# A change to a kernel

A Trainium2 kernel in raw Bass. Each change is traced through the code before it is run; then its result is given, and at the end why.

## The inputs

From the reference program:

~~~python
D_MODEL = 1024
BATCH = 1
SEQ = 512
DEPTH = 1
HEAD_DIM = 64
ATTN_GROUPS = ((128, 1), (512, 4), (2048, 16))
HEADS_PER_GROUP = 4
N_ATTN_HEADS = HEADS_PER_GROUP * len(ATTN_GROUPS)
ATTN_WIDTH = N_ATTN_HEADS * HEAD_DIM
BLK = 128
ROPE_THETA = 10000.0
SGU_CHUNK = 128
SGU_GROUPS = 12
SGU_GROUP_DIM = 64
SGU_WIDTH = SGU_GROUPS * SGU_GROUP_DIM
IN_WIDTH = 3 * ATTN_WIDTH + 2 * SGU_WIDTH + 2 * D_MODEL
SPLITS = (ATTN_WIDTH, 2 * ATTN_WIDTH, 3 * ATTN_WIDTH, 3 * ATTN_WIDTH + 2 * SGU_WIDTH, 3 * ATTN_WIDTH + 2 * SGU_WIDTH + D_MODEL)
N_EXPERTS = 32
TOP_K = 4
D_EXPERT = D_MODEL
SWIGLU_LIMIT = 7.0
SWIGLU_ALPHA = 1.702
MOE_BLOCK = 128
EPS = 1e-6
NEG_INF = -1e30
kernel_name = "hybrid_dilated_attn_sgu_moe"
_drawn_inputs = setup_inputs
def setup_inputs(seed: int = 0) -> dict:
    key = jax.random.key(seed)
    ks = jax.random.split(key, 20)
    f32 = jnp.float32
    nrm = lambda k, shape, scale: jax.random.normal(k, shape, f32) * scale
    x = jax.random.normal(ks[0], (BATCH, SEQ, D_MODEL), f32)
    offset = jax.random.randint(ks[1], (BATCH, 1), 0, 1024, dtype=jnp.int32)
    positions = offset + jnp.arange(SEQ, dtype=jnp.int32)[None, :]
    return {
        "x": x,
        "positions": positions,
        "norm1_g": 1.0 + nrm(ks[2], (DEPTH, D_MODEL), 0.02),
        "w_in": nrm(ks[3], (DEPTH, D_MODEL, IN_WIDTH), D_MODEL ** -0.5),
        "q_norm_g": 1.0 + nrm(ks[4], (DEPTH, HEAD_DIM), 0.02),
        "k_norm_g": 1.0 + nrm(ks[5], (DEPTH, HEAD_DIM), 0.02),
        "sgu_ln_g": 1.0 + nrm(ks[6], (DEPTH, SGU_WIDTH), 0.02),
        "sgu_ln_b": nrm(ks[7], (DEPTH, SGU_WIDTH), 0.02),
        "w_spatial": nrm(ks[8], (DEPTH, SGU_GROUPS, SGU_CHUNK, SGU_CHUNK), SGU_CHUNK ** -0.5),
        "b_spatial": 1.0 + nrm(ks[9], (DEPTH, SGU_GROUPS, SGU_CHUNK), 0.1),
        "w_branch_a": nrm(ks[10], (DEPTH, ATTN_WIDTH, D_MODEL), ATTN_WIDTH ** -0.5),
        "w_branch_b": nrm(ks[11], (DEPTH, SGU_WIDTH, D_MODEL), SGU_WIDTH ** -0.5),
        "w_out": nrm(ks[12], (DEPTH, D_MODEL, D_MODEL), D_MODEL ** -0.5),
        "norm2_g": 1.0 + nrm(ks[13], (DEPTH, D_MODEL), 0.02),
        "w_router": nrm(ks[14], (DEPTH, D_MODEL, N_EXPERTS), D_MODEL ** -0.5),
        "b_router": nrm(ks[15], (DEPTH, N_EXPERTS), 0.01),
        "w_gate_up": nrm(ks[16], (DEPTH, N_EXPERTS, D_MODEL, 2 * D_EXPERT), D_MODEL ** -0.5),
        "b_gate_up": nrm(ks[17], (DEPTH, N_EXPERTS, 2 * D_EXPERT), 0.01),
        "w_down": nrm(ks[18], (DEPTH, N_EXPERTS, D_EXPERT, D_MODEL), D_EXPERT ** -0.5),
        "b_down": nrm(ks[19], (DEPTH, N_EXPERTS, D_MODEL), 0.01),
    }
def setup_inputs(seed=0):
    import zlib
    import numpy as np
    out = dict(_drawn_inputs(seed))
    spreads = {}
    factors = {'q_norm_g': 5.157, 'k_norm_g': 7.281, 'b_gate_up': 8.0, 'b_down': 8.0, 'sgu_ln_b': 3.037}
    for name, (base, spread) in spreads.items():
        noise = np.random.default_rng([zlib.crc32(name.encode()), seed]).standard_normal(out[name].shape)
        drawn = base * np.exp(spread * noise) if base else spread * noise
        out[name] = __import__('jax').numpy.asarray(drawn.astype(out[name].dtype))
    for name, factor in factors.items():
        out[name] = (out[name] * factor).astype(out[name].dtype)
    return out
~~~

## The kernel

This version passes the check below. Parts that the changes do not touch are left out, as marked.

~~~python
from contextlib import ExitStack
import numpy as np
import concourse.bass as bass
from concourse import mybir
P = 128
F32 = mybir.dt.float32
I32 = mybir.dt.int32
U32 = mybir.dt.uint32
ALU = mybir.AluOpType
# ... lines 10 to 15 stand in the diff
class Steps:
    def __init__(self, eng, sem, before=0):
        self.eng, self.sem, self.before, self.n = eng, sem, before, 0
# ... lines 19 to 22 left out
def hybrid_layer(nc, x, positions, norm1_g, w_in, q_norm_g, k_norm_g, sgu_ln_g, sgu_ln_b, w_spatial,
                 b_spatial, w_branch_a, w_branch_b, w_out, norm2_g, w_router, b_router, w_gate_up,
                 b_gate_up, w_down, b_down, out):
    _, T, D = x.shape
    TT = T // P
    KD = D // P
    HD = q_norm_g.shape[1]
    HALF = HD // 2
    AW = w_branch_a.shape[1]
# ... lines 32 to 34 left out
    HPG = HEADS // GROUPS
    GW = HPG * HD
    SG = w_spatial.shape[1]
    SW = SG * HD
    E = w_router.shape[2]
    F = w_down.shape[2]
    KF = F // P
    TOPK = 4
    CW = 256
    PAIRS = D // CW
# ... lines 45 to 48 left out
    LIMIT, ALPHA = 7.0, 1.702
    COL_V = 3 * AW + SW
    COL_U = 3 * AW
    COL_GA = 3 * AW + 2 * SW
# ... lines 53 to 58 stand in the diff
        def sem(name):
            return ctx.enter_context(nc.semaphore(name))
        SLOT = 2 * F
        ring = sb("ring", [P, RING, SLOT])
        flat = ring[:, :, :].rearrange("p s n -> p (s n)")
        qk = flat[:, 0:2 * TT * AW].rearrange("p (k t n) -> p k t n", k=2, t=TT)
        at = 2 * TT * AW
# ... lines 66 to 78 left out
        work = sb("work", [P, 20480])
        o_x, o_h, o_qk, o_a, o_s = 0, 4096, 8192, 14336, 17408
        xs = work[:, o_x:o_x + TT * D].rearrange("p (t n) -> p t n", t=TT)
        hT = work[:, o_h:o_h + KD * T].rearrange("p (k t) -> p k t", k=KD)
        qkT = work[:, o_qk:o_qk + 12 * T].rearrange("p (k t) -> p k t", k=12)
        mergedT = work[:, o_qk:o_qk + KD * T].rearrange("p (k t) -> p k t", k=KD)
# ... lines 85 to 99 stand in the diff
        act = work[:, o_h + 3 * D:o_h + 4 * D].rearrange("p (k c) -> p k c", k=KF)
        sel = work[:, o_a + TT * D:o_a + TT * D + TT * P].rearrange("p (t c) -> p t c", t=TT)
        aux_at = o_a + TT * D + TT * P
        aux = work[:, aux_at:aux_at + TT * E * 2].rearrange("p (t e a) -> p t e a", t=TT, e=E)
        hot_at = aux_at + TT * E * 2
        hot = work[:, hot_at:hot_at + TT * TOPK * E].rearrange("p (t k e) -> p t k e", t=TT, k=TOPK)
        hotg_at = hot_at + TT * TOPK * E
        hotg = work[:, hotg_at:hotg_at + TT * TOPK * E].rearrange("p (t k e) -> p t k e", t=TT, k=TOPK)
        assert hotg_at + TT * TOPK * E <= 20480
# ... lines 109 to 115 stand in the diff
        wspT = sb("wspT", [P, SG, P])
        cos_t = sb("cos_t", [P, 8, HALF])
        sin_t = sb("sin_t", [P, 8, HALF])
# ... lines 119 to 125 stand in the diff
        bsp = sb("bsp", [P, SG])
        g1 = sb("g1", [P, KD])
        pos_i = sb("pos_i", [P, 8], I32)
# ... lines 129 to 133 left out
        mstat = sb("mstat", [P, 12, HPG])
        nmstat = sb("nmstat", [P, 12, HPG])
        lstat = sb("lstat", [P, 12, HPG])
# ... lines 137 to 143 stand in the diff
        idx = sb("idx", [P, 1], U32)
        scf = sc[:, :, :].rearrange("p a n -> p (a n)")
        lg = scf[:, 0:128].rearrange("p (t e) -> p t e", t=TT)
# ... lines 147 to 154 left out
        nblk = scf[:, 544:576]
        scan = scf[:, 576:576 + 96].rearrange("p (a n) -> p a n", a=2)
# ... lines 157 to 170 stand in the diff
        s_chunk = [sem(f"chunk_loaded{s}") for s in range(4)]
        consts = sem("consts_made")
# ... lines 173 to 191 left out
        out_done, out_read = sem("out_done"), sem("out_read")
# ... lines 193 to 198 left out
        s_slot = [sem(f"slot_loaded{s}") for s in range(RING)]
        slot_used = sem("slot_used")
# ... lines 201 to 209 stand in the diff
        smalls = [
            (pos_i[:, 0:4], pos.rearrange("(j p) -> p j", p=P)),
            (pos_i[:, 4:8], pos.rearrange("(p j) -> p j", p=P)),
            (g1[:, :], norm1_g[0].rearrange("(k p) -> p k", p=P)),
            (qkg[:, 0, :], q_norm_g[0].partition_broadcast(P)),
            (qkg[:, 1, :], k_norm_g[0].partition_broadcast(P)),
# ... lines 216 to 229 stand in the diff
            return [u % 4 - 1, u % 4] if 0 < u < 4 else [u % 4]
        def unit_width(u):
# ... lines 232 to 264 left out
        def _(sp):
            for t in range(TT):
                sp.dma_start(xs[:, t, :], x[0, t * P:(t + 1) * P, :]).then_inc(s_x, 16)
            last = {}
            for n in range(CHUNKS):
                w, c, k = chunk_src(n)
                s = chunk_slot(n)
                if s in last:
                    sp.wait_ge(*chunk_used(last[s]))
                last[s] = n
                sp.dma_start(stream[s][:, 0:k * CW].rearrange("p (k n) -> p k n", k=k),
# ... lines 276 to 281 stand in the diff
                if s < KD:
                    return ring[:, s, :], gate_up[s * P:(s + 1) * P, :]
# ... lines 284 to 286 left out
            for s in range(RING):
                if s >= KD:
# ... lines 289 to 295 stand in the diff
            items = sp.value_load(meta_i[0:1, 3 * MI:3 * MI + 1], min_val=E, max_val=E + 15)
            with sp.Fori(1, items) as i:
                e = sp.value_load(meta_i[0:1, bass.ds(i, 1)], min_val=0, max_val=E - 1)
                gu = w_gate_up[0, bass.ds(e, 1)].rearrange("e k n -> (e k) n")
# ... lines 300 to 306 stand in the diff
                        sp.wait_ge(slot_used, (i - 1) * (RING - 2) + s + 1 - (s > KD - 1))
                    sp.dma_start(*slot_copy(s, gu, dn)).then_inc(s_slot[s], 16)
            sp.wait_ge(y_added, items * 16)
            sp.dma_start(out[0], y_acc[0:T, :]).then_inc(out_stored, 16)
            sp.wait_ge(out_stored, 16)
        @block.gpsimd
        def _(pool):
            step = Steps(pool, pool_step)
            pool.sem_inc(rows_free, 1)
            pool.sem_inc(merged, 1)
            step(pool.memset(ident[:, :], 0.0))
            pool.affine_select(out=ident[:, :], in_=ident[:, :], compare_op=ALU.not_equal, fill=1.0, base=0,
                               pattern=[[-1, P]], channel_multiplier=1).then_inc(consts, 1)
            step(pool.memset(ones[:, :], 1.0))
            pool.affine_select(out=upper[:, :], in_=ones[:, :], compare_op=ALU.is_gt, fill=0.0, base=0,
                               pattern=[[1, P]], channel_multiplier=-1)
# ... lines 323 to 326 left out
            pool.affine_select(out=wsp_raw, in_=wsp_raw, compare_op=ALU.is_ge, fill=0.0, base=0,
                               pattern=[[0, SG], [-1, P]], channel_multiplier=1).then_inc(consts, 1)
            step(pool.memset(band[:, :], 0.0))
            step(pool.affine_select(out=band[:, :], in_=band[:, :], compare_op=ALU.is_ge, fill=NEG, base=P,
                                    pattern=[[-1, 2 * P]], channel_multiplier=1))
            step(pool.affine_select(out=band[:, :], in_=band[:, :], compare_op=ALU.is_ge, fill=NEG, base=0,
                                    pattern=[[1, 2 * P]], channel_multiplier=-1))
            pool.iota(dist, pattern=[[-1, P]], base=T, channel_multiplier=1)
            pool.iota(iota_e[:, :], pattern=[[1, E]], base=0, channel_multiplier=0,
# ... lines 336 to 341 stand in the diff
            pool.affine_select(out=pick[:, :, :].rearrange("p i (a d) -> p i a d", a=2),
                               in_=pick[:, :, :].rearrange("p i (a d) -> p i a d", a=2),
                               compare_op=ALU.is_equal, fill=0.0, base=0,
                               pattern=[[-1, 2], [-2, 2], [0, HD]], channel_multiplier=1).then_inc(consts, 1)
            for kind in range(2):
                for t in range(TT):
                    pool.wait_ge(scaled, kind * TT + t + 1)
                    v = qk[:, kind, t, :].rearrange("p (h d) -> p h d", d=HD)
                    pool.tensor_tensor(v, v, qkg[:, kind, :].unsqueeze(1).to_broadcast([P, HEADS, HD]),
                                       ALU.mult).then_inc(gained, 1)
            for t in range(TT):
                pool.wait_ge(ln_scaled, t + 1)
                step(pool.tensor_tensor(ztok[:, t, :], ztok[:, t, :], lnb[:, 0, :], ALU.mult))
                pool.tensor_tensor(ztok[:, t, :], ztok[:, t, :], lnb[:, 1, :], ALU.add).then_inc(ln_done, 1)
            with pool.Fori(0, PAIRS) as i:
                for jj in range(2):
                    pool.wait_ge(part_b, 2 * i + jj + 1)
                    m = mergedT[:, bass.ds(2 * i + jj, 1), :].rearrange("p a t -> p (a t)")
                    pool.tensor_tensor(m, m, pt[:, jj * T:jj * T + T], ALU.add).then_inc(merged, 1)
# ... lines 361 to 376 stand in the diff
        def _(ae):
            ae.sem_inc(yrow_ready, 1)
            for dst, src in smalls:
                ae.dma_start(dst, src, allow_slow_non_contiguous=True).then_inc(s_small, 16)
# ... lines 381 to 389 left out
            for b in range(SETUP):
                ae.wait_ge(setup_t, b + 1)
                src = bank[:, 4 + b % 4, :]
# ... lines 393 to 400 left out
            ae.sem_inc(proj_read, 2)
            for kind in range(3):
                for g in range(GROUPS):
                    for t in range(TT):
                        n = kind * 12 + g * TT + t
                        ae.wait_ge(proj_done, n + 1)
                        dst = (qk[:, kind] if kind < 2 else vtok)[:, t, g * GW:(g + 1) * GW]
                        ae.copy(dst, bank[:, n % 2, 0:CW]).then_inc(proj_read, 1)
# ... lines 409 to 424 left out
            for s in range(SLOTS):
# ... lines 426 to 429 left out
                if s < 24:
                    ae.wait_ge(proj_done, 36 + s + 1)
                    c, t = divmod(s, TT)
                    dst = ztok if c < 3 else utok
# ... lines 434 to 444 left out
            for a in range(2):
                for g in range(GROUPS):
                    ae.wait_ge(ml_t, 3 * a + g + 1)
                    src, dst = bank[0:HPG, 2 + 3 * a + g, :], mlrow[:, a, g, :]
                    if g > 0:
                        dst = dst.rearrange("p (m s) -> p s m", s=4)
                        src = src.rearrange("p (s m) -> p s m", s=4)
                    ae.copy(dst, src).then_inc(ml_e, 1)
            ae.wait_ge(gexp_in, 1)
            ae.activation(wrow, wrow, ACT.Exp, scale=SCALE).then_inc(gexp, 1)
            for k in range(KA):
                ae.wait_ge(sgu_t, k + 1)
                ae.copy(sguT[:, k, :], bank[:, 2 + k, :]).then_inc(sgu_e, 1)
            ae.sem_inc(gate_read, 4)
            with ae.Fori(0, PAIRS) as i:
                for ab in range(2):
                    for jj in range(2):
# ... lines 462 to 464 left out
                        ae.activation(sc[:, ab, jj * T:jj * T + T], bank[:, 4 * jj + ab, :],
                                      ACT.Sigmoid).then_inc(gate_read, 1)
            for t in range(TT):
                ae.wait_ge(out_read, 4 * (PAIRS - 1) + t + 1)
# ... lines 469 to 472 left out
            for t in range(TT):
                ae.wait_ge(hf_t, t + 1)
                b = 2 * (t % 2)
                ae.copy(hfT[:, :, t * P:(t + 1) * P].rearrange("p (a k) c -> p a k c", a=2),
# ... lines 477 to 482 stand in the diff
                        bank[:, 6 + half, :].rearrange("p (k c) -> p k c", k=4)).then_inc(gather_read, 1)
            ae.wait_ge(meta_loaded, 1)
            items = ae.value_load(meta_i[0:1, 3 * MI:3 * MI + 1], min_val=E, max_val=E + 15)
# ... lines 486 to 506 stand in the diff
            ve.wait_ge(consts, 4)
            step(ve.tensor_scalar(dist, dist, 3, None, ALU.bitwise_and))
# ... lines 509 to 511 left out
            ve.tensor_scalar(rs[:, :], ss[:, :], 1.0 / D, EPS, ALU.mult, ALU.add).then_inc(rms_var, 1)
            ve.wait_ge(rms_root, 1)
            step(ve.reciprocal(rs[:, :], rs[:, :]))
            for t in range(TT):
                ve.tensor_scalar(xr[:, t, :], xs[:, t, :], rs[:, t:t + 1], None, ALU.mult).then_inc(xr_ready, 1)
# ... lines 517 to 522 left out
            for which, dst in ((0, trig[:, 2]), (1, trig[:, 3])):
# ... lines 524 to 526 left out
                src = ang
                for part in TWO_PI:
                    step(ve.scalar_tensor_tensor(out=dst, in0=n_t, scalar=-part, in1=src, op0=ALU.mult, op1=ALU.add))
                    src = dst
                step(ve.tensor_scalar(dst, dst, 0.5 * float(np.pi) * which, PI_IN, ALU.add, ALU.min))
                step(ve.tensor_scalar(dst, dst, -PI_IN, None, ALU.max))
            ve.sem_inc(trig_ready, 1)
            for k in range(KD):
                ve.wait_ge(hT_t, k + 1)
                ve.tensor_scalar(hT[:, k, :], bank[:, k % 4, :], g1[:, k:k + 1], None, ALU.mult).then_inc(hT_e, 1)
# ... lines 537 to 610 left out
            for g in range(SG):
                ve.wait_ge(mix_done, g + 1)
                u_g = utok[:, :, g * HD:(g + 1) * HD]
                ve.scalar_tensor_tensor(out=u_g, in0=bank[:, g % 2, 0:TT * HD].rearrange("p (t d) -> p t d", t=TT),
                                        scalar=bsp[:, g:g + 1], in1=u_g, op0=ALU.add, op1=ALU.mult).then_inc(mix_read, 1)
# ... lines 616 to 619 left out
            ve.tensor_tensor(wrow, mr, mrow.unsqueeze(1).to_broadcast([HPG, GROUPS, T]), ALU.subtract).then_inc(gexp_in, 1)
# ... lines 621 to 625 left out
            ve.tensor_tensor(wrow, wrow, drow.unsqueeze(1).to_broadcast([HPG, GROUPS, T]), ALU.mult).then_inc(wrow_ready, 1)
            for k in range(KA):
                ve.wait_ge(spread_done, k + 1)
                ve.tensor_tensor(attnT[:, k, :], attnT[:, k, :], bank[:, 2 + k, :], ALU.mult).then_inc(spread_read, 1)
            ve.sem_inc(y_read, 4)
            with ve.Fori(0, PAIRS) as i:
                for ab in range(2):
                    for jj in range(2):
# ... lines 634 to 636 left out
                        if ab == 0:
                            dst = mergedT[:, bass.ds(2 * i + jj, 1), :].rearrange("p a t -> p (a t)")
                        else:
                            dst = pt[:, jj * T:jj * T + T]
# ... lines 641 to 644 left out
                        if ab == 1:
                            ve.wait_ge(y_read, n + 1 + 4)
                            ve.sem_inc(part_b, 1)
            for c in range(PAIRS):
                for t in range(TT):
# ... lines 650 to 652 left out
                    ve.tensor_tensor(v, v, bank[:, n % 2, 0:CW], ALU.add).then_inc(out_read, 1)
            ve.wait_ge(rms2_sum, TT)
# ... lines 655 to 661 stand in the diff
            ve.wait_ge(logit_done, 1)
            step(ve.tensor_tensor(lg, bank[:, 4, 0:TT * E].rearrange("p (t e) -> p t e", t=TT),
# ... lines 664 to 675 left out
            ve.tensor_reduce(chosen, hot.rearrange("p t k e -> p t e k"), AX_X, ALU.add).then_inc(chosen_ready, 1)
            ve.wait_ge(topexp, 1)
            step(ve.tensor_reduce(gsum, ge, AX_X, ALU.add))
            step(ve.reciprocal(gsum, gsum))
# ... lines 680 to 686 stand in the diff
            ve.tensor_scalar(posm, posm, -1.0, None, ALU.add)
            step(ve.tensor_copy(cnt, bank[:, 5, TT * E:TT * E + E]))
# ... lines 689 to 704 left out
            step(ve.scalar_tensor_tensor(out=cmpn, in0=iota_e[:, :], scalar=meta[:, 0:1], in1=cnt,
                                         op0=ALU.is_equal, op1=ALU.mult))
# ... lines 707 to 774 stand in the diff
            for b in range(SETUP):
                if b >= 4:
                    pe.wait_ge(setup_e, b - 3)
                for a in range(4):
                    dst = bank[:, 4 + b % 4, :]
# ... lines 780 to 796 left out
            pe.wait_ge(setup_e, SETUP)
# ... lines 798 to 907 left out
            pe.wait_ge(merged, 2 * PAIRS + 1)
            pe.wait_ge(gate_read, 4 + 4 * PAIRS)
            for c in range(PAIRS):
                w = stream[c].rearrange("p (k n) -> p k n", k=KD)
                pe.wait_ge(s_chunk[c], 16 * chunk_turn[15 + 4 * PAIRS + c])
                for t in range(TT):
                    n = c * TT + t
                    if n >= 2:
                        pe.wait_ge(out_read, n - 1)
# ... lines 917 to 920 left out
            pe.wait_ge(out_read, 4 * PAIRS)
# ... lines 922 to 939 left out
                              start=(s == 0), stop=(s == t))
            for s in range(TT):
# ... lines 942 to 947 stand in the diff
            ins.then_inc(metarow_done, 1)
            pe.wait_ge(meta_loaded, 1)
            items = pe.value_load(meta_i[0:1, 3 * MI:3 * MI + 1], min_val=E, max_val=E + 15)
            def by_width(cls, work_at):
                with pe.If(cls < 1):
                    work_at(WIDTHS[0])
                with pe.Else():
                    with pe.If(cls < 2):
                        work_at(WIDTHS[1])
                    with pe.Else():
                        work_at(P)
# ... lines 959 to 970 left out
            def first_gather(N):
# ... lines 972 to 1021 stand in the diff
def kernel(**inputs):
# ... lines 1023 to 1035 left out
~~~

## The check

Each version is built for the chip and then run in the instruction-level simulator with its race detector on. The run must end, and the outputs must be finite and agree with the reference within bounds. A version can fail by a data race, a semaphore race, a deadlock, NaN or inf, wrong values, a read of memory that it has not written, or a refusal by the build. The simulator fills memory that was never written with NaN and refuses most reads of bytes that still belong to an earlier tile.

## Change 1, to the kernel above

~~~diff
--- before.py
+++ after.py
@@ -10,6 +10,7 @@
 ACT = mybir.ActivationFunctionType
 AX_X = mybir.AxisListType.X
 WIDTHS = (64, 96)
+HW = WIDTHS[0]
 ROUND = 1.5 * 2.0 ** 23
 PI_IN = 3.1415925
 TWO_PI = (6.28125, 0.0019354820251464844, -1.7484556025237907e-07)
@@ -53,6 +54,7 @@
     COL_GB = COL_GA + D
     assert T == 4 * P and GW == CW and SW == AW and D == F and KD == 8
     RING = KD + KF // 2
+    BW = D // 2
     with ExitStack() as ctx:
         def sb(name, shape, dt=F32):
             return ctx.enter_context(nc.sbuf_tensor(name, shape, dt))
@@ -85,15 +87,17 @@
         g2b = work[:, o_qk + KD * T:o_qk + KD * T + D]
         attnT = work[:, o_a:o_a + KA * T].rearrange("p (k t) -> p k t", k=KA)
         sguT = work[:, o_s:o_s + KA * T].rearrange("p (k t) -> p k t", k=KA)
-        bias_raw = work[0:E, o_qk:o_qk + 3 * F]
+        bias_raw = work[0:E, o_qk:o_qk + 2 * F]
+        bdn = work[0:E, o_qk + (KD * T) + D:o_qk + (KD * T) + 2 * D]
         wsp_raw = work[:, o_a:o_a + SG * P].rearrange("p (g s) -> p g s", g=SG)
         bsp_raw = work[0:SG, o_a + SG * P:o_a + SG * P + P]
         lnb = work[:, o_s:o_s + 2 * SW].rearrange("p (a n) -> p a n", a=2)
         hf = work[:, o_a:o_a + TT * D].rearrange("p (t n) -> p t n", t=TT)
         hfT = hT
         xgT = work[:, o_qk:o_qk + KD * P].rearrange("p (k c) -> p k c", k=KD)
-        yT = work[:, o_qk + D:o_qk + 2 * D].rearrange("p (k c) -> p k c", k=KD)
-        yrow = work[:, o_qk + 2 * D:o_qk + 3 * D]
+        yrow = work[:, o_qk + D:o_qk + 2 * D]
+        gu_tok = work[:, o_qk + 2 * D:o_qk + 4 * D].rearrange("p (b n) -> p b n", b=4)
+        bsum = work[:, o_h:o_h + TT * D].rearrange("p (t n) -> p t n", t=TT)
         gate = work[:, o_h:o_h + D].rearrange("p (k c) -> p k c", k=KF)
         up = work[:, o_h + D:o_h + 2 * D].rearrange("p (k c) -> p k c", k=KF)
         sg = work[:, o_h + 2 * D:o_h + 3 * D].rearrange("p (k c) -> p k c", k=KF)
@@ -109,7 +113,7 @@
         sc = sb("sc", [P, 2, 1024])
         pt = sb("pt", [P, 1024])
         dist = pt[:, 0:P].bitcast(I32)
-        slots_iota = pt[:, 0:T]
+        slots_iota, slots_twice = pt[:, 0:T], pt[:, T:T + P]
         ident = sb("ident", [P, P])
         upper = sb("upper", [P, P])
         ones = sb("ones", [P, P])
@@ -119,7 +123,7 @@
         band = sb("band", [P, 2 * P])
         diag = sb("diag", [P, P])
         qkg = sb("qkg", [P, 2, HD])
-        biases = sb("biases", [P, 3 * KF, E])
+        biases = sb("biases", [P, 2 * KF, E])
         wr = sb("wr", [P, KD, E])
         brb = sb("brb", [P, E])
         pick = sb("pick", [HPG, 2, P])
@@ -137,7 +141,7 @@
         bn = sb("bn", [P, TT, 2, 6])
         mv = sb("mv", [P, TT, 2])
         iota_e = sb("iota_e", [P, E])
-        pcol = sb("pcol", [P, 2])
+        pcol = sb("pcol", [P, 3])
         tiny = sb("tiny", [P, 16])
         MI = 64
         meta_i = cos_t[0:1, 0:4 * MI // HALF, :].rearrange("p a c -> p (a c)").bitcast(I32)
@@ -157,14 +161,18 @@
         cmpe = scf[:, 672:704]
         cmpn = scf[:, 704:736]
         meta = scf[:, 736:740]
-        bias_now = scf[:, 768:768 + 3 * KF]
+        bias_now = scf[:, 768:768 + 2 * KF]
         aux_now = scf[:, 800:800 + 2 * TT].rearrange("p (t a) -> p t a", t=TT)
         slot_now = scf[:, 810:812]
         slot_next = scf[:, 812:814]
         slot_pad = scf[:, 814:815]
         rel = scf[:, 816:820]
+        row_f = scf[:, 820:821]
+        gates = scf[:, 1024:1024 + TT * E].rearrange("p (t e) -> p t e", t=TT)
+        gatesT = scf[0:E, 1280:1280 + T]
         bank = ctx.enter_context(nc.psum_tensor("bank", [P, 8, 512], F32))
         y_acc = nc.dram_tensor("y_acc", [T + P, D], F32, kind="Internal").ap()
+        y_halves = y_acc.rearrange("t (h n) -> (t h) n", h=2)
         s_x, s_small, s_g2 = sem("x_loaded"), sem("small_loaded"), sem("g2_loaded")
         psum_clear, trig_ready, trig_done = sem("psum_clear"), sem("trig_ready"), sem("trig_done")
         consts2, ln_scaled = sem("moe_consts_made"), sem("ln_scaled")
@@ -201,9 +209,13 @@
         sel_ready, gather_done, gather_read = sem("sel_ready"), sem("gather_done"), sem("gather_read")
         gu_done, gated, sig_done, act_ready, up_read = (
             sem("gate_up_done"), sem("gate_ready"), sem("sigmoid_done"), sem("act_ready"), sem("gu_read"))
-        down_done, yT_ready, rows_done, yrow_ready, y_added = (
-            sem("down_done"), sem("yT_ready"), sem("rows_done"), sem("yrow_ready"), sem("y_added"))
+        down_done, yrow_ready, y_added = sem("down_done"), sem("yrow_ready"), sem("y_added")
+        gu_out_a, gu_out_b, gu_t = sem("gate_up_out_a"), sem("gate_up_out_b"), sem("gate_up_transposed")
+        gates_ready, gatesT_t, gatesT_e, bsum_done, bsum_read, bias_added = (
+            sem("gates_ready"), sem("gatesT_transposed"), sem("gatesT_evacuated"), sem("bias_sum_done"),
+            sem("bias_sum_read"), sem("bias_added"))
         slot_idx, slot_idx_read, now_ready = sem("slot_idx_done"), sem("slot_idx_read"), sem("slot_now_ready")
+        row_ready = sem("slot_rows_ready")
         out_stored, add_turn, rows_free = sem("out_stored"), sem("add_turn"), sem("rows_free")
         block = ctx.enter_context(nc.Block())
         pos = positions[0]
@@ -216,14 +228,13 @@
             (wsp_raw, w_spatial[0].rearrange("g t s -> t g s")),
             (bsp_raw, b_spatial[0]),
             (bias_raw[:, 0:2 * F], b_gate_up[0]),
-            (bias_raw[:, 2 * F:3 * F], b_down[0]),
             (wr[:, :, :], w_router[0].rearrange("(k p) e -> p k e", p=P)),
             (brb[:, :], b_router[0].partition_broadcast(P)),
             (lnb[:, 0, :], sgu_ln_g[0].partition_broadcast(P)),
             (lnb[:, 1, :], sgu_ln_b[0].partition_broadcast(P)),
         ]
         SMALL = len(smalls)
-        SETUP = SG // 4 + 1 + 3 * KF // 4
+        SETUP = SG // 4 + 1 + 2 * KF // 4
         CONSTS = 5
         SLOTS = 31
         def unit_blocks(u):
@@ -276,6 +287,7 @@
                              w[0].rearrange("(k p) n -> p k n", p=P)[:, :, c:c + CW]).then_inc(s_chunk[s], 16)
             sp.wait_ge(o_read, 12)
             sp.dma_start(g2b, norm2_g[0].partition_broadcast(P)).then_inc(s_g2, 16)
+            sp.dma_start(bdn, b_down[0]).then_inc(s_g2, 16)
             sp.wait_ge(sgu_t, KA)
             sp.wait_ge(spread_done, KA)
             def slot_copy(s, gate_up, down):
@@ -289,7 +301,7 @@
                     sp.wait_ge(*chunk_used(CHUNKS - 4 + s - KD))
                 sp.dma_start(*slot_copy(s, w_gate_up[0, 0], w_down[0, 0])).then_inc(s_slot[s], 16)
             for t in range(TT):
-                sp.wait_ge(out_read, 4 * (PAIRS - 1) + t + 1)
+                sp.wait_ge(bias_added, t + 1)
                 sp.dma_start(y_acc[t * P:(t + 1) * P, :], xs[:, t, :]).then_inc(x1_stored, 16)
             sp.dma_start(y_acc[T:T + P, :], xs[:, 0, :]).then_inc(x1_stored, 16)
             sp.wait_ge(meta_loaded, 1)
@@ -300,7 +312,7 @@
                 dn = w_down[0, bass.ds(e, 1)].rearrange("e k n -> (e k) n")
                 for s in range(RING):
                     if s == KD - 1:
-                        sp.wait_ge(gu_done, i * 4)
+                        sp.wait_ge(gu_done, i * 2)
                     elif s == RING - 1:
                         sp.wait_ge(down_done, i)
                     else:
@@ -336,6 +348,9 @@
                       allow_small_or_imprecise_dtypes=True)
             pool.iota(pcol[:, 0:1], pattern=[[1, 1]], base=0, channel_multiplier=1,
                       allow_small_or_imprecise_dtypes=True)
+            step(pool.memset(pcol[:, 2:3], 1.0))
+            pool.affine_select(out=pcol[:, 2:3], in_=pcol[:, 2:3], compare_op=ALU.is_ge, fill=0.0, base=-HW,
+                               pattern=[[0, 1]], channel_multiplier=1)
             pool.iota(pcol[:, 1:2], pattern=[[1, 1]], base=T + 1, channel_multiplier=1,
                       allow_small_or_imprecise_dtypes=True).then_inc(consts, 1)
             step(pool.memset(pick[:, :, :], 1.0))
@@ -361,16 +376,26 @@
             pool.wait_ge(out_done, 1)
             pool.iota(slots_iota, pattern=[[1, T]], base=0, channel_multiplier=0,
                       allow_small_or_imprecise_dtypes=True)
+            pool.iota(slots_twice, pattern=[[0, 2], [1, HW]], base=0, channel_multiplier=0,
+                      allow_small_or_imprecise_dtypes=True)
             pool.iota(aux[:, :, :, 0], pattern=[[P, TT], [0, E]], base=1, channel_multiplier=1,
                       allow_small_or_imprecise_dtypes=True).then_inc(consts2, 1)
+            for t in range(TT):
+                pool.wait_ge(bsum_read, t + 1)
+                pool.tensor_tensor(xs[:, t, :], xs[:, t, :], bsum[:, t, :], ALU.add).then_inc(bias_added, 1)
             pool.wait_ge(meta_loaded, 1)
             items = pool.value_load(meta_i[0:1, 3 * MI:3 * MI + 1], min_val=E, max_val=E + 15)
             with pool.Fori(0, items) as i:
                 pool.wait_ge(yrow_ready, i + 2)
                 pool.wait_ge(x1_stored, 16 * (TT + 1))
                 pool.sem_inc(add_turn, 1)
-                pool.indirect_dma_start(y_acc, bass.IndirectOffsetOnAxis(ap=idx[:, 0:1], axis=0), yrow, None,
-                                        compute_op=ALU.add).then_inc(y_added, 16)
+                cls = pool.value_load(meta_i[0:1, bass.ds(i + 2 * MI, 1)], min_val=0, max_val=2)
+                with pool.If(cls < 1):
+                    pool.indirect_dma_start(y_halves, bass.IndirectOffsetOnAxis(ap=idx[:, 0:1], axis=0),
+                                            yrow[:, 0:BW], None, compute_op=ALU.add).then_inc(y_added, 16)
+                with pool.Else():
+                    pool.indirect_dma_start(y_acc, bass.IndirectOffsetOnAxis(ap=idx[:, 0:1], axis=0), yrow, None,
+                                            compute_op=ALU.add).then_inc(y_added, 16)
                 pool.wait_ge(y_added, i * 16 + 16)
                 pool.sem_inc(rows_free, 1)
         @block.scalar
@@ -477,6 +502,12 @@
                         bank[:, b:b + 2, :].rearrange("p a (k c) -> p a k c", k=4)).then_inc(hf_e, 1)
             ae.wait_ge(topd, 1)
             ae.activation(ge, ge, ACT.Exp).then_inc(topexp, 1)
+            ae.wait_ge(gatesT_t, 1)
+            ae.copy(gatesT, bank[0:E, 7, :]).then_inc(gatesT_e, 1)
+            for t in range(TT):
+                ae.wait_ge(bsum_done, t + 1)
+                b = 2 * (t % 2)
+                ae.copy(bsum[:, t, :], bank[:, b:b + 2, :].rearrange("p a n -> p (a n)")).then_inc(bsum_read, 1)
             def read_gather(half, n):
                 ae.wait_ge(gather_done, n)
                 ae.copy(xgT[:, 4 * half:4 * half + 4, :],
@@ -486,21 +517,33 @@
             read_gather(0, 1)
             read_gather(1, 2)
             with ae.Fori(0, items) as i:
+                cls = ae.value_load(meta_i[0:1, bass.ds(i + 2 * MI, 1)], min_val=0, max_val=2)
+                def sigmoids(N):
+                    for h in range(2):
+                        ae.wait_ge(gated, 2 * i + h + 1)
+                        ae.activation(sg[:, 4 * h:4 * h + 4, 0:N], gate[:, 4 * h:4 * h + 4, 0:N], ACT.Sigmoid,
+                                      scale=ALPHA).then_inc(sig_done, 1)
                 for h in range(2):
-                    ae.wait_ge(gated, 2 * i + h + 1)
-                    ae.activation(sg[:, 4 * h:4 * h + 4, :], gate[:, 4 * h:4 * h + 4, :], ACT.Sigmoid,
-                                  scale=ALPHA).then_inc(sig_done, 1)
+                    ae.wait_ge(gu_done, 2 * i + h + 1)
+                    ae.copy(gu_tok[:, h, :], bank[:, h, :]).then_inc(gu_out_a, 1)
+                with ae.If(cls < 1):
+                    sigmoids(HW)
+                with ae.Else():
+                    sigmoids(P)
                 for h in range(2):
                     read_gather(h, 2 * i + h + 3)
-                ae.wait_ge(rows_done, i + 2)
-                ae.wait_ge(now_ready, i + 1)
-                ae.wait_ge(rows_free, i + 1)
-                ae.activation(yrow, bank[:, 4:6, :].rearrange("p a n -> p (a n)"), ACT.Copy,
-                              scale=slot_now[:, 1:2]).then_inc(yrow_ready, 1)
+                def scale_rows(dst, src):
+                    ae.wait_ge(down_done, i + 1)
+                    ae.wait_ge(now_ready, i + 1)
+                    ae.wait_ge(rows_free, i + 1)
+                    ae.activation(dst, src, ACT.Copy, scale=slot_now[:, 1:2]).then_inc(yrow_ready, 1)
+                with ae.If(cls < 1):
+                    scale_rows(yrow[:, 0:BW], bank[:, 4, :])
+                with ae.Else():
+                    scale_rows(yrow, bank[:, 4:6, :].rearrange("p a n -> p (a n)"))
         @block.vector
         def _(ve):
             step = Steps(ve, dve_step)
-            ve.sem_inc(yT_ready, 1)
             for b in range(8):
                 ins = ve.memset(bank[:, b, :], 0.0)
             ins.then_inc(psum_clear, 1)
@@ -655,7 +698,7 @@
             ve.tensor_scalar(rs[:, :], ss[:, :], 1.0 / D, EPS, ALU.mult, ALU.add).then_inc(rms2_var, 1)
             ve.wait_ge(rms2_root, 1)
             step(ve.reciprocal(rs[:, :], rs[:, :]))
-            ve.wait_ge(s_g2, 16)
+            ve.wait_ge(s_g2, 32)
             for t in range(TT):
                 ve.scalar_tensor_tensor(out=hf[:, t, :], in0=xs[:, t, :], scalar=rs[:, t:t + 1], in1=g2b,
                                         op0=ALU.mult, op1=ALU.mult).then_inc(hf_ready, 1)
@@ -680,7 +723,9 @@
             step(ve.tensor_tensor(ge, ge, gsum.unsqueeze(2).to_broadcast([P, TT, TOPK]), ALU.mult))
             step(ve.tensor_tensor(hotg, hot, ge.unsqueeze(3).to_broadcast([P, TT, TOPK, E]), ALU.mult))
             ve.wait_ge(consts2, 1)
-            step(ve.tensor_reduce(aux[:, :, :, 1], hotg.rearrange("p t k e -> p t e k"), AX_X, ALU.add))
+            ve.tensor_reduce(gates, hotg.rearrange("p t k e -> p t e k"), AX_X, ALU.add).then_inc(gates_ready, 1)
+            ve.wait_ge(gates_ready, 1)
+            step(ve.tensor_copy(aux[:, :, :, 1], gates))
             ve.wait_ge(place_done, 1)
             places = bank[:, 5, 0:TT * E].rearrange("p (t e) -> p t e", t=TT)
             step(ve.scalar_tensor_tensor(out=posm, in0=places, scalar=1.0, in1=chosen, op0=ALU.add, op1=ALU.mult))
@@ -707,68 +752,86 @@
             step(ve.tensor_reduce(tiny[:, 2:3], cmpn, AX_X, ALU.add))
             step(ve.scalar_tensor_tensor(out=tiny[:, 3:4], in0=meta[:, 1:2], scalar=-float(P), in1=tiny[:, 2:3],
                                          op0=ALU.mult, op1=ALU.add))
-            step(ve.tensor_scalar(tiny[:, 4:5], tiny[:, 3:4], float(WIDTHS[0]), None, ALU.is_gt))
+            step(ve.tensor_scalar(tiny[:, 5:6], meta[:, 1:2], 0.0, None, ALU.is_gt))
+            step(ve.scalar_tensor_tensor(out=tiny[:, 4:5], in0=tiny[:, 3:4], scalar=float(WIDTHS[0]), in1=tiny[:, 5:6],
+                                         op0=ALU.is_gt, op1=ALU.max))
             step(ve.scalar_tensor_tensor(out=meta[:, 2:3], in0=tiny[:, 3:4], scalar=float(WIDTHS[1]), in1=tiny[:, 4:5],
                                          op0=ALU.is_gt, op1=ALU.add))
+            step(ve.tensor_scalar(tiny[:, 6:7], tiny[:, 4:5], -float(T), float(T), ALU.mult, ALU.add))
+            step(ve.scalar_tensor_tensor(out=meta[:, 1:2], in0=meta[:, 1:2], scalar=float(P), in1=tiny[:, 6:7],
+                                         op0=ALU.mult, op1=ALU.add))
             ve.tensor_copy(meta[:, 3:4], ends[:, E - 1:E]).then_inc(meta_ready, 1)
             ve.wait_ge(metarow_done, 1)
             ve.tensor_copy(meta_i, bank[0:1, 6, 0:4 * MI]).then_inc(meta_loaded, 1)
             ve.wait_ge(meta_loaded, 1)
             items = ve.value_load(meta_i[0:1, 3 * MI:3 * MI + 1], min_val=E, max_val=E + 15)
-            def select(e, b):
+            def select(e, at):
                 ve.tensor_copy(aux_now, aux[:, :, bass.ds(e, 1), :].rearrange("p t e a -> p t (e a)"))
                 step_v(ve.tensor_copy(rel, posm[:, :, bass.ds(e, 1)].rearrange("p t e -> p (t e)")))
                 for t in range(TT):
-                    ins = ve.tensor_scalar(sel[:, t, :], slots_iota[:, bass.ds(b * P, P)], rel[:, t:t + 1], None,
+                    ins = ve.tensor_scalar(sel[:, t, :], pt[:, bass.ds(at, P)], rel[:, t:t + 1], None,
                                            ALU.is_equal)
                 ins.then_inc(sel_ready, 1)
             step_v = Steps(ve, dve_moe)
-            select(0, 0)
+            at0 = ve.value_load(meta_i[0:1, MI:MI + 1], min_val=0, max_val=T)
+            select(0, at0)
             MOE_STEPS = 11
             ve.wait_ge(slot_idx, 1)
             ve.tensor_copy(slot_next, bank[:, 0, 0:2]).then_inc(slot_idx_read, 1)
+            ve.wait_ge(bias_added, TT)
             with ve.Fori(0, items) as i:
                 step_v = Steps(ve, dve_moe, i * MOE_STEPS + 1)
                 e = ve.value_load(meta_i[0:1, bass.ds(i, 1)], min_val=0, max_val=E - 1)
-                ve.wait_ge(yT_ready, i + 1)
+                cls = ve.value_load(meta_i[0:1, bass.ds(i + 2 * MI, 1)], min_val=0, max_val=2)
                 step_v(ve.tensor_copy(bias_now, biases[:, :, bass.ds(e, 1)].rearrange("p j e -> p (j e)")))
                 e1 = ve.value_load(meta_i[0:1, bass.ds(i + 1, 1)], min_val=0, max_val=E - 1)
-                b1 = ve.value_load(meta_i[0:1, bass.ds(i + 1 + MI, 1)], min_val=0, max_val=3)
+                at1 = ve.value_load(meta_i[0:1, bass.ds(i + 1 + MI, 1)], min_val=0, max_val=T)
                 ve.wait_ge(slot_idx, i + 1)
-                select(e1, b1)
+                select(e1, at1)
                 ve.wait_ge(rows_free, i + 1)
                 ve.wait_ge(yrow_ready, i + 1)
                 ve.wait_ge(slot_idx_read, i + 1)
                 ve.tensor_copy(slot_now, slot_next)
                 step_v(ve.tensor_scalar(slot_pad, slot_next[:, 0:1], 0.0, pcol[:, 1:2], ALU.is_equal, ALU.mult))
-                ve.scalar_tensor_tensor(out=idx[:, :], in0=slot_next[:, 0:1], scalar=-1.0, in1=slot_pad,
-                                        op0=ALU.add, op1=ALU.add).then_inc(now_ready, 1)
-                for h in range(2):
+                ve.scalar_tensor_tensor(out=row_f, in0=slot_next[:, 0:1], scalar=-1.0, in1=slot_pad,
+                                        op0=ALU.add, op1=ALU.add).then_inc(row_ready, 1)
+                def swiglu(h, N, g_in, u_in):
                     lo, hi = 4 * h, 4 * h + 4
-                    bg = bias_now[:, lo:hi].unsqueeze(2).to_broadcast([P, 4, P])
-                    bu = bias_now[:, KF + lo:KF + hi].unsqueeze(2).to_broadcast([P, 4, P])
-                    g_h, u_h, s_h, a_h = gate[:, lo:hi, :], up[:, lo:hi, :], sg[:, lo:hi, :], act[:, lo:hi, :]
-                    ve.wait_ge(gu_done, 4 * i + 2 * h + 1)
-                    step_v(ve.tensor_tensor(g_h, bank[:, h, :].rearrange("p (k c) -> p k c", k=4), bg, ALU.add))
+                    bg = bias_now[:, lo:hi].unsqueeze(2).to_broadcast([P, 4, N])
+                    bu = bias_now[:, KF + lo:KF + hi].unsqueeze(2).to_broadcast([P, 4, N])
+                    g_h, u_h, s_h, a_h = (v[:, lo:hi, 0:N] for v in (gate, up, sg, act))
+                    ve.wait_ge(gu_t, 2 * i + h + 1)
+                    step_v(ve.tensor_tensor(g_h, g_in, bg, ALU.add))
                     ve.tensor_scalar(g_h, g_h, LIMIT, None, ALU.min).then_inc(gated, 1)
-                    ve.wait_ge(gu_done, 4 * i + 2 * h + 2)
-                    step_v(ve.tensor_tensor(u_h, bank[:, 2 + h, :].rearrange("p (k c) -> p k c", k=4), bu, ALU.add))
+                    step_v(ve.tensor_tensor(u_h, u_in, bu, ALU.add))
                     step_v(ve.tensor_scalar(u_h, u_h, LIMIT, -LIMIT, ALU.min, ALU.max))
                     step_v(ve.scalar_tensor_tensor(out=u_h, in0=u_h, scalar=1.0, in1=g_h, op0=ALU.add, op1=ALU.mult))
                     ve.wait_ge(sig_done, 2 * i + h + 1)
                     ve.tensor_tensor(a_h, u_h, s_h, ALU.mult).then_inc(act_ready, 1)
-                ve.wait_ge(down_done, i + 1)
-                ve.wait_ge(rows_done, i + 1)
-                ve.tensor_tensor(yT.rearrange("p (a k) c -> p a k c", a=2),
-                                 bank[:, 4:6, :].rearrange("p a (k c) -> p a k c", k=4),
-                                 bias_now[:, 2 * KF:3 * KF].rearrange("p (a k) -> p a k", a=2).unsqueeze(3)
-                                 .to_broadcast([P, 2, 4, P]), ALU.add).then_inc(yT_ready, 1)
+                with ve.If(cls < 1):
+                    ve.wait_ge(row_ready, i + 1)
+                    ve.scalar_tensor_tensor(out=idx[:, :], in0=row_f, scalar=2.0, in1=pcol[:, 2:3],
+                                            op0=ALU.mult, op1=ALU.add).then_inc(now_ready, 1)
+                    ve.sem_inc(gu_out_b, 2)
+                    n_steps = step_v.n
+                    for h in range(2):
+                        both = bank[:, 2 + h, :].rearrange("p (k a c) -> p k a c", k=4, a=2)
+                        swiglu(h, HW, both[:, :, 0, :], both[:, :, 1, :])
+                with ve.Else():
+                    step_v.n = n_steps
+                    ve.wait_ge(row_ready, i + 1)
+                    ve.tensor_copy(idx[:, :], row_f).then_inc(now_ready, 1)
+                    for h in range(2):
+                        ve.wait_ge(gu_done, 2 * i + h + 1)
+                        ve.tensor_copy(gu_tok[:, 2 + h, :], bank[:, 2 + h, :]).then_inc(gu_out_b, 1)
+                    for h in range(2):
+                        swiglu(h, P, bank[:, h, :].rearrange("p (k c) -> p k c", k=4),
+                               bank[:, 2 + h, :].rearrange("p (k c) -> p k c", k=4))
                 ve.wait_ge(slot_idx, i + 2)
                 ve.tensor_copy(slot_next, bank[:, 0, 0:2]).then_inc(slot_idx_read, 1)
                 assert step_v.n == MOE_STEPS, step_v.n
         @block.tensor
         def _(pe):
-            pe.sem_inc(rows_done, 1)
             pe.wait_ge(psum_clear, 1)
             pe.wait_ge(consts, 3)
             pe.wait_ge(s_small, 16 * SMALL)
@@ -942,6 +1005,19 @@
                 ins = pe.matmul(bank[:, 5, TT * E:TT * E + E], ones[:, :], chosen[:, s, :],
                                 start=(s == 0), stop=(s == TT - 1))
             ins.then_inc(place_done, 1)
+            pe.wait_ge(gates_ready, 1)
+            pe.wait_ge(s_g2, 32)
+            for t in range(TT):
+                ins = pe.transpose(bank[0:E, 7, t * P:(t + 1) * P], gates[:, t, :], ident[:, :])
+            ins.then_inc(gatesT_t, 1)
+            pe.wait_ge(gatesT_e, 1)
+            for t in range(TT):
+                if t >= 2:
+                    pe.wait_ge(bsum_read, t - 1)
+                for b in range(2):
+                    ins = pe.matmul(bank[:, 2 * (t % 2) + b, :], gatesT[:, t * P:(t + 1) * P], bdn[:, b * BW:(b + 1) * BW],
+                                    start=True, stop=True)
+                ins.then_inc(bsum_done, 1)
             pe.wait_ge(meta_ready, 1)
             for c in range(4):
                 ins = pe.matmul(bank[0:1, 6, c * MI:(c + 1) * MI], meta[:, c:c + 1], ident[:, 0:MI], start=True, stop=True)
@@ -972,50 +1048,68 @@
                 gather(0, N)
                 gather(1, N)
             by_width(cls0, first_gather)
+            pe.wait_ge(bsum_read, TT)
             slots_of()
             with pe.Fori(0, items) as i:
                 cls = pe.value_load(meta_i[0:1, bass.ds(i + 2 * MI, 1)], min_val=0, max_val=2)
                 cls1 = pe.value_load(meta_i[0:1, bass.ds(i + 1 + 2 * MI, 1)], min_val=0, max_val=2)
                 pe.wait_ge(gather_read, 2 * i + 2)
                 pe.wait_ge(slot_idx_read, i + 1)
-                def gate_up(N):
+                def gate_up(halves):
                     for k in range(KD):
                         pe.wait_ge(s_slot[k], 16 * (i + 1))
-                        for b in (0, 2, 1, 3):
-                            for f in range(4):
-                                ins = pe.matmul(bank[:, b, f * P:f * P + N],
-                                                ring[:, k, (4 * b + f) * P:(4 * b + f + 1) * P], xgT[:, k, 0:N],
-                                                start=(k == 0 and f == 0), stop=(k == KD - 1), skip_group_check=True)
+                        for h in range(2):
+                            for a in range(2):
+                                out_ap, x_k = ((bank[a * HW:(a + 1) * HW, h, :], xgT[:, k, 0:HW]) if halves else
+                                               (bank[:, 2 * a + h, :], xgT[:, k, :]))
+                                at = a * F + h * BW
+                                ins = pe.matmul(out_ap, x_k, ring[:, k, at:at + BW], start=(k == 0), stop=(k == KD - 1))
                             if k == KD - 1:
                                 ins.then_inc(gu_done, 1)
                         if k < KD - 1:
                             ins.then_inc(slot_used, 1)
-                by_width(cls, gate_up)
+                def transpose_gu(halves):
+                    for h in range(2):
+                        pe.wait_ge(gu_out_a, 2 * i + h + 1)
+                        pe.wait_ge(gu_out_b, 2 * i + h + 1)
+                        for j in range(4):
+                            f = slice(j * P, (j + 1) * P)
+                            if halves:
+                                ins = pe.transpose(bank[:, 2 + h, f], gu_tok[:, h, f], ident[:, :])
+                            else:
+                                pe.transpose(bank[:, h, f], gu_tok[:, h, f], ident[:, :])
+                                ins = pe.transpose(bank[:, 2 + h, f], gu_tok[:, 2 + h, f], ident[:, :])
+                        ins.then_inc(gu_t, 1)
+                with pe.If(cls < 1):
+                    gate_up(True)
+                    transpose_gu(True)
+                with pe.Else():
+                    gate_up(False)
+                    transpose_gu(False)
                 pe.wait_ge(sel_ready, i + 2)
                 by_width(cls1, lambda N: gather(0, N))
                 pe.wait_ge(yrow_ready, i + 1)
-                def down(N):
+                def down(halves):
                     for j in range(KF):
                         s = KD + j // 2
                         if j % 2 == 0:
                             pe.wait_ge(s_slot[s], 16 * (i + 1))
                         if j % 4 == 0:
                             pe.wait_ge(act_ready, 2 * i + j // 4 + 1)
-                        for d in range(KD):
-                            at = (j % 2) * D + d * P
-                            ins = pe.matmul(bank[:, 4 + d // 4, (d % 4) * P:(d % 4) * P + N], ring[:, s, at:at + P],
-                                            act[:, j, 0:N], start=(j == 0 and d % 4 == 0), stop=(j == KF - 1),
-                                            skip_group_check=True)
+                        for b in range(2):
+                            out_ap, a_j = ((bank[b * HW:(b + 1) * HW, 4, :], act[:, j, 0:HW]) if halves else
+                                           (bank[:, 4 + b, :], act[:, j, :]))
+                            at = (j % 2) * D + b * BW
+                            ins = pe.matmul(out_ap, a_j, ring[:, s, at:at + BW], start=(j == 0), stop=(j == KF - 1))
                         if j % 2 == 1 and j < KF - 1:
                             ins.then_inc(slot_used, 1)
                     ins.then_inc(down_done, 1)
-                by_width(cls, down)
+                with pe.If(cls < 1):
+                    down(True)
+                with pe.Else():
+                    down(False)
                 by_width(cls1, lambda N: gather(1, N))
                 slots_of()
-                pe.wait_ge(yT_ready, i + 2)
-                for d in range(KD):
-                    ins = pe.transpose(bank[:, 4 + d // 4, (d % 4) * P:(d % 4 + 1) * P], yT[:, d, :], ident[:, :])
-                ins.then_inc(rows_done, 1)
 _INS = ["x", "positions", "norm1_g", "w_in", "q_norm_g", "k_norm_g", "sgu_ln_g", "sgu_ln_b", "w_spatial", "b_spatial",
         "w_branch_a", "w_branch_b", "w_out", "norm2_g", "w_router", "b_router", "w_gate_up", "b_gate_up", "w_down",
         "b_down"]
~~~

### Trace

1. The hunks, in order.
- `HW = 64`; `BW = 512`.
- `bias_raw` shrinks to 2F. New views are `bdn`, `gu_tok` and `bsum`; `yrow` moves; `yT` goes.
- `slots_twice` is `pt[:, 512:640]`. `biases` has 2·KF rows and `pcol` has three columns.
- `row_f`, `gates` and `gatesT` are new in `scf`; `y_halves` is a view of `y_acc`.
- Semaphores: `yT_ready` and `rows_done` go, and ten names come.
- Setup: one small load fewer, SETUP = 3+1+4 = 8.
- SP: `bdn` load on `s_g2`, `bias_added` wait, `gu_done` at 2 per item.
- Pool: third `pcol` column, second iota, bias add into `xs`, scatter split by class.
- ACT: `gatesT`, `bsum`, `gu_tok` copies, sigmoids by width, `yrow` by class.
- VE: `s_g2` at 32, `gates`, meta arithmetic, both swiglu branches.
- PE: bias sum, token-major gate/up, transposes, down.

2. Addresses in `work`. `bdn` is 8192+4096+1024 = 13312 to 14336, ending at `o_a`. `g2b` is 12288 to 13312. `xgT` is 8192–9216, `yrow` 9216–10240, `gu_tok` 10240–12288. None of these collide. `bdn` covers `qkT` tiles 10 and 11, and its load follows `sp.wait_ge(o_read, 12)`, as the `g2b` load over tiles 8 and 9 does. The lines incrementing `o_read` are left out. Two DMAs share `s_g2`, but both waits are at 32, the full sum, so no partial count can satisfy them.

3. Can `bsum` (4096–8192) destroy `hfT` too early? ACT writes it after `bsum_done`. That increment is on PE behind the logit matmuls, whose result VE needed before `gates_ready`. Matmuls complete in order. Then `gate` in the same bytes is first written by VE after `ve.wait_ge(bias_added, TT)`, which follows Pool's reads of all four tiles. `sg` follows `gated`. Closed.

4. `xs` gains the bias on Pool. VE's reads for `hf` precede `gates_ready`, and the chain VE → PE → ACT → Pool orders them. SP stores tile t at `bias_added` t+1. The pad rows copy tile 0, also ready.

5. The bias sum: `gates` transposes to `bank[0:E, 7, :]`, and ACT empties it before PE proceeds. Matmuls use K = 32, M = 128, N = 512 in banks 0/1 and 2/3. t=2 waits `bsum_read` 1, t=3 waits 2. `slots_of`, which publishes what VE reads from bank 0, follows `pe.wait_ge(bsum_read, TT)`. First gather writes banks 6 and 7, both already read. The sum of gate times `b_down` equals the removed per-item term. `scf` 1024–1151 and 1280–1791 lie inside 2048 columns; no other printed view of `scf` overlaps them, and lines 147 to 154 are left out.

6. Does this form a cycle? VE supplies `gates_ready` before waiting `place_done`. PE supplies `place_done` before waiting `gates_ready`. Pool supplies `consts2` before waiting `bsum_read`. ACT's `gatesT_t` wait comes after `topexp`. No cycle.

7. Meta values. For b=0, count 50: tiny5=0, tiny4=0, class 0, start 512. For b=0, count 80: tiny4=1, class 1, start 0. For b=1, count 130: remainder 2, tiny5=1, so class 1 and start 128. The old start is read by tiny3 and tiny5 before it is overwritten, and each producer is stepped. The slice at 512 ends at 640, inside `pt`. Its iota gives 0..63 twice, after `out_done`, when all uses of `pt` by VE and Pool are over.

8. Scatter. In class 0 slots p and p+64 name the same token. `idx` = 2·row + (p≥64), where `pcol[:, 2:3]` keeps 1 for p−64≥0. The largest pad index is 2·639+1 = 1279 of 1280 rows, and all indices are distinct, as the Trainium skill's DMA page demands of an accumulating scatter. Wide classes copy `row_f`. `y_added` rises by 16 on either branch, and Pool waits before the next item. `row_f` is read only after `row_ready` i+1. `idx` is rewritten only after `rows_free` i+1.

9. Gate/up narrow: outputs are `bank[0:64, h, :]` and `bank[64:128, h, :]`, each with `start=(k == 0)`. Does the second start erase the first group? The Trainium skill's PSUM page says the clear covers the bank times the quadrants written; 0–1 and 2–3 are disjoint, so no. N is 512, one bank. `skip_group_check` is gone; both groups are whole-bank and cover separate quadrants. How groups are checked is not shown.

10. Layout: the narrow transpose of `gu_tok[:, h, f]` puts gate tokens in columns 0–63 and up tokens in 64–127 of each block, exactly `"p (k a c) -> p k a c"`. Wide uses bank h for gate and 2+h for up.

11. Reuse of banks. Wide transposes overwrite bank h and 2+h after `gu_out_a` and `gu_out_b` reach 2i+h+1, when ACT and VE have read them. Item 0 needs 1, 2; item 5 needs 11, 12. The narrow branch adds 2 to `gu_out_b` at once, and it transposes into banks 2 and 3, which VE left before `act_ready` 2i. Bank 0 is rewritten by `slots_of` only after down waited `act_ready` 2i+2. `gu_tok` is rewritten after the next `gu_done`, behind the earlier transposes on PE.

12. VE steps: bias 1, rel 1, pad 1, swiglu 4·2 = 8, total 11. The Else branch resets `step_v.n = n_steps`, so both branches reach 11.

13. Removed `rows_done` and `yT_ready`: ACT now waits `down_done` i+1 for banks 4 and 5, and PE's down waits `yrow_ready` i+1 before writing them. `slot_now` is rewritten after `yrow_ready` i+1. ACT takes gather 2i+4 after down(i), which needs item i−1's `yrow`, not item i's. At the last item the same gathers are still produced and read. No cycle.

14. Ring: `slot_used` is 7+3 = 10 = RING−2 per item; slot 7 uses `gu_done` 2i and slot 11 uses `down_done` i. All agree.

15. Width 96 now runs full-width matmuls over `xgT` columns 96–127. Those come from stale PSUM columns, memset at the start and later overwritten by TensorE. A pad slot's gate is 0, so finite junk becomes 0 in pad rows. The sources of bank 6 and 7 leftovers are partly left out; the printed memset makes them written.

16. Down narrow writes output halves to partitions 0–63 and 64–127 of bank 4. `yrow[:, 0:BW]` is scaled by the duplicated gate and goes to half rows, matching step 8.

17. No fault is found. The riskiest new access is the pair of half-array accumulations in one bank together with the half-row scatter. The quadrant-wise clear and `scalar=2.0, in1=pcol[:, 2:3]` close them. Remaining doubt lies in the group check and the left-out `o_read` lines. A pass is forecast.

Verdict before the run: it passes the check (chance of passing: 79 in 100).

### Result

The version passed the check.

## Why change 1 passed

A near version failed with a semaphore race:

~~~text
SemaphoreRace: DVE (I-1521) waits for semaphore $102 g2_loaded >= 16, which can be met by SP (I-123) (incremented it to 16) and also by SP (I-124) (incremented it to 32): on hardware the wait may pass after either.
~~~

From that version to this one:

~~~diff
--- before.py
+++ after.py
@@ -699,5 +699,5 @@
             ve.wait_ge(rms2_root, 1)
             step(ve.reciprocal(rs[:, :], rs[:, :]))
-            ve.wait_ge(s_g2, 16)
+            ve.wait_ge(s_g2, 32)
             for t in range(TT):
                 ve.scalar_tensor_tensor(out=hf[:, t, :], in0=xs[:, t, :], scalar=rs[:, t:t + 1], in1=g2b,
~~~

The easiest place to break is the semaphore `s_g2`. The change adds `sp.dma_start(bdn, b_down[0]).then_inc(s_g2, 16)` directly after the `g2b` load, with no wait between the two DMAs. Both are in flight on one semaphore, whose full sum is 16 + 16 = 32.

Before VE reads `g2b` into `hf`, this version has `ve.wait_ge(s_g2, 32)`. PE has the same threshold before its matmuls read `bdn`. Neither wait can be met until both loads have landed.

The near version differs only in that VE line, which still says 16. Its message names that wait and the two SP increments, to 16 and to 32, that can meet it. The pair is thus pinned: VE on `g2_loaded`, and the two loads I-123 and I-124, likely `g2b` then `bdn` by issue order.

The deciding rule stands in the message, and the Trainium skill's DMA page agrees. Up to 16 engines finish independently, so with two DMAs on one semaphore part of the later load's increments can fill the count while the earlier load is incomplete. VE could then scale with a partly loaded `g2b`. That stale read on a chip was not run.

The trace in hindsight. The forecast was right. Step 2 decided it: it saw the two DMAs on `s_g2` and that both waits stand at 32, "the full sum, so no partial count can satisfy them". Recounted, 16 + 16 = 32. Step 17 named the half-array accumulation and scatter as riskiest, whereas the near failure lies in step 2's place. Recounts hold: 11 VE steps, 10 `slot_used` increments per item, and a last index of 1279 in 1280 half rows. The pass settles, for the checker, step 9's door on the group check and step 2's on the left-out `o_read` increments. Step 15 rested partly on left-out lines for the bank leftovers, and no NaN turned up.

To carry over. When a change adds a second DMA to a semaphore that already signals another load, with nothing ordering the two, check every existing wait on it. Each that either load can meet must ask for the sum of both increments, even where its engine reads only the first load's bytes, or the second load needs a semaphore of its own.
